# A change to a kernel

A Trainium2 kernel in Tile. Each change is traced through the code before it is run; then its result is given, and at the end why.

## The reference

~~~python
import jax, jax.numpy as jnp
from jax import lax
import numpy as np
D_MODEL = 1024
BATCH = 1
SEQ = 1024
DEPTH = 1
POOL_WIDTH = 512
POOL_WINDOWS = (2, 4, 8, 16)
N_POOL_GROUPS = len(POOL_WINDOWS)
POOL_GROUP = POOL_WIDTH // N_POOL_GROUPS
N_Q_HEADS = 8
N_KV_HEADS = 2
HEAD_DIM = 64
Q_GROUP = N_Q_HEADS // N_KV_HEADS
Q_WIDTH = N_Q_HEADS * HEAD_DIM
KV_WIDTH = N_KV_HEADS * HEAD_DIM
WINDOW = 128
BLOCK = 128
N_BRANCHES = 2
IN_WIDTH = POOL_WIDTH + Q_WIDTH + 2 * KV_WIDTH + N_BRANCHES * D_MODEL
D_FF = ((8 * D_MODEL + 3 * 256 - 1) // (3 * 256)) * 256
EPS = 1e-6
kernel_name = "hybrid_pool_swa_gated_encoder"
def rms_norm(x, gain):
    xf = x.astype(jnp.float32)
    y = xf * lax.rsqrt(jnp.mean(xf * xf, axis=-1, keepdims=True) + EPS)
    return (y * gain.astype(jnp.float32)).astype(x.dtype)
def alibi_slopes():
    h = jnp.arange(1, N_Q_HEADS + 1, dtype=jnp.float32)
    return jnp.exp2(-8.0 * h / N_Q_HEADS)
def multiscale_pool(z, w_group, scale):
    B, S, _ = z.shape
    zf = z.astype(jnp.float32)
    cs = jnp.pad(jnp.cumsum(zf, axis=1), ((0, 0), (1, 0), (0, 0)))
    t = jnp.arange(S)
    outs = []
    for g, w in enumerate(POOL_WINDOWS):
        sl = slice(g * POOL_GROUP, (g + 1) * POOL_GROUP)
        lo = jnp.clip(t - w // 2, 0, S)
        hi = jnp.clip(t + w // 2, 0, S)
        csg = cs[..., sl]
        count = (hi - lo).astype(jnp.float32)[None, :, None]
        mean = (csg[:, hi] - csg[:, lo]) / count
        outs.append(mean - zf[..., sl])
    d = jnp.stack(outs, axis=2).astype(z.dtype)
    y = jnp.einsum("bsgc,gcd->bsgd", d, w_group).reshape(B, S, POOL_WIDTH)
    return y * scale
def band_blocks(t, nb):
    B = t.shape[0]
    t = jnp.pad(t, ((0, 0), (BLOCK, BLOCK), (0, 0), (0, 0)))
    t = t.reshape(B, nb + 2, BLOCK, N_KV_HEADS, HEAD_DIM)
    return jnp.concatenate([t[:, :-2], t[:, 1:-1], t[:, 2:]], axis=2)
def windowed_gqa(q, k, v, sink):
    B, S, _ = q.shape
    nb = S // BLOCK
    qb = (q * (HEAD_DIM ** -0.5)).reshape(B, nb, BLOCK, N_KV_HEADS, Q_GROUP, HEAD_DIM)
    kb = band_blocks(k.reshape(B, S, N_KV_HEADS, HEAD_DIM), nb)
    vb = band_blocks(v.reshape(B, S, N_KV_HEADS, HEAD_DIM), nb)
    scores = jnp.einsum("bnqhgd,bnkhd->bnhgqk", qb, kb).astype(jnp.float32)
    a = jnp.arange(BLOCK)[:, None]
    c = jnp.arange(3 * BLOCK)[None, :]
    absdist = jnp.abs(a - c + BLOCK)
    kpos = (jnp.arange(nb)[:, None] - 1) * BLOCK + jnp.arange(3 * BLOCK)[None, :]
    kvalid = (kpos >= 0) & (kpos < S)
    mask = (absdist <= WINDOW)[None, :, :] & kvalid[:, None, :]
    slopes = alibi_slopes().reshape(N_KV_HEADS, Q_GROUP)[:, :, None, None]
    scores = scores - slopes * absdist.astype(jnp.float32)
    scores = jnp.where(mask[None, :, None, None, :, :], scores, -jnp.inf)
    sink_l = sink.astype(jnp.float32).reshape(N_KV_HEADS, Q_GROUP)[:, :, None, None]
    m = jnp.maximum(jnp.max(scores, axis=-1, keepdims=True), sink_l)
    p = jnp.exp(scores - m)
    denom = jnp.sum(p, axis=-1, keepdims=True) + jnp.exp(sink_l - m)
    p = (p / denom).astype(v.dtype)
    out = jnp.einsum("bnhgqk,bnkhd->bnqhgd", p, vb)
    return out.reshape(B, S, Q_WIDTH)
def setup_inputs(seed: int = 0) -> dict:
    key = jax.random.key(seed)
    ks = jax.random.split(key, 16)
    f32 = jnp.float32
    def dense(k, shape, fan_in):
        return jax.random.normal(k, shape, f32) * (fan_in ** -0.5)
    def gain(k, shape):
        return 1.0 + 0.05 * jax.random.normal(k, shape, f32)
    return {
        "x": jax.random.normal(ks[0], (BATCH, SEQ, D_MODEL), f32),
        "norm_mix": gain(ks[1], (DEPTH, D_MODEL)),
        "w_in": dense(ks[2], (DEPTH, D_MODEL, IN_WIDTH), D_MODEL),
        "w_pool_group": dense(ks[3], (DEPTH, N_POOL_GROUPS, POOL_GROUP, POOL_GROUP), POOL_GROUP),
        "pool_scale": gain(ks[4], (DEPTH, POOL_WIDTH)),
        "sink": 0.5 * jax.random.normal(ks[5], (DEPTH, N_Q_HEADS), f32),
        "w_pool_branch": dense(ks[6], (DEPTH, POOL_WIDTH, D_MODEL), POOL_WIDTH),
        "w_attn_branch": dense(ks[7], (DEPTH, Q_WIDTH, D_MODEL), Q_WIDTH),
        "w_out": dense(ks[8], (DEPTH, D_MODEL, D_MODEL), D_MODEL),
        "norm_ffn": gain(ks[9], (DEPTH, D_MODEL)),
        "w_ffn_gate": dense(ks[10], (DEPTH, D_MODEL, D_FF), D_MODEL),
        "w_ffn_up": dense(ks[11], (DEPTH, D_MODEL, D_FF), D_MODEL),
        "w_ffn_down": dense(ks[12], (DEPTH, D_FF, D_MODEL), D_FF),
        "norm_final": gain(ks[13], (D_MODEL,)),
    }
def reference(x, norm_mix, w_in, w_pool_group, pool_scale, sink, w_pool_branch,
              w_attn_branch, w_out, norm_ffn, w_ffn_gate, w_ffn_up, w_ffn_down, norm_final):
    splits = [POOL_WIDTH,
              POOL_WIDTH + Q_WIDTH,
              POOL_WIDTH + Q_WIDTH + KV_WIDTH,
              POOL_WIDTH + Q_WIDTH + 2 * KV_WIDTH,
              POOL_WIDTH + Q_WIDTH + 2 * KV_WIDTH + D_MODEL]
    h = x
    for l in range(DEPTH):
        u = rms_norm(h, norm_mix[l])
        proj = u @ w_in[l]
        z_pool, q, k, v, g_pool, g_attn = jnp.split(proj, splits, axis=-1)
        y_pool = multiscale_pool(z_pool, w_pool_group[l], pool_scale[l]) @ w_pool_branch[l]
        y_attn = windowed_gqa(q, k, v, sink[l]) @ w_attn_branch[l]
        merged = jax.nn.sigmoid(g_pool) * y_pool + jax.nn.sigmoid(g_attn) * y_attn
        h = h + merged @ w_out[l]
        u = rms_norm(h, norm_ffn[l])
        h = h + (jax.nn.silu(u @ w_ffn_gate[l]) * (u @ w_ffn_up[l])) @ w_ffn_down[l]
    return rms_norm(h, norm_final)
_drawn_inputs = setup_inputs
def setup_inputs(seed=0):
    import zlib
    import numpy as np
    out = dict(_drawn_inputs(seed))
    spreads = {}
    factors = {'sink': 8.0}
    for name, (base, spread) in spreads.items():
        noise = np.random.default_rng([zlib.crc32(name.encode()), seed]).standard_normal(out[name].shape)
        drawn = base * np.exp(spread * noise) if base else spread * noise
        out[name] = __import__('jax').numpy.asarray(drawn.astype(out[name].dtype))
    for name, factor in factors.items():
        out[name] = (out[name] * factor).astype(out[name].dtype)
    return out
~~~

## The kernel

This version passes the check below. Parts that the changes do not touch are left out, as marked.

~~~python
# ... lines 1 to 4 stand in the diff
from concourse.masks import make_identity
from concourse._compat import with_exitstack
F32 = mybir.dt.float32
F32R = mybir.dt.float32r
I32 = mybir.dt.int32
AF = mybir.ActivationFunctionType
ALU = mybir.AluOpType
P = 128
S = 1024
D = 1024
KT = D // P
NT = S // P
HALF = 512
POOL_WINDOWS = (2, 4, 8, 16)
NH = 8
HD = 64
FF = 2816
NF = FF // P
EPS = 1e-6
# ... lines 24 to 28 left out
PAD = 8
SPILL = 14
TAIL = 4
STEPS = (0, 0, 1, 1, 1, 1, 1, 1, 1, 1, 2, 2, 1, 1, 2, 2, 2, 2, 2)
# ... lines 33 to 38 stand in the diff
                   w_attn_branch, w_out, norm_ffn, w_ffn_gate, w_ffn_up, w_ffn_down, norm_final, out):
    nc = tc.nc
    x, out = x[0], out[0]
    w_in, w_out = w_in[0], w_out[0]
    w_pb, w_ab = w_pool_branch[0], w_attn_branch[0]
    w_g, w_u, w_d = w_ffn_gate[0], w_ffn_up[0], w_ffn_down[0]
    const = ctx.enter_context(tc.tile_pool(name="const", bufs=1))
    wpool = ctx.enter_context(tc.tile_pool(name="wpool", bufs=1))
    psum = ctx.enter_context(tc.tile_pool(name="psum", bufs=8, space=bass.MemoryType.PSUM))
    dram = ctx.enter_context(tc.tile_pool(name="dram", bufs=1, space=bass.MemoryType.DRAM))
    h_dram = dram.tile([S, D], F32, name="h_dram")
# ... lines 50 to 53 left out
    p_dram = dram.tile([512, S], F32, name="p_dram")
    def bank(name="b"):
        return psum.tile([P, 512], F32, tag="b", name=name)
    def as32(t):
        return t.bitcast(F32)
    def split(src, hi, lo, scale=None, eng=None):
        if scale is None:
            ins = nc.scalar.copy(out=hi, in_=src)
            (eng or nc.vector).tensor_tensor(out=lo, in0=src, in1=as32(hi), op=ALU.subtract)
        else:
            ins = nc.scalar.activation(out=hi, in_=src, func=AF.Copy, scale=scale)
            nc.vector.scalar_tensor_tensor(out=lo, in0=src, scalar=scale, in1=as32(hi),
                                           op0=ALU.mult, op1=ALU.subtract)
        return ins.ins
    specs, ready = [], []
    state = {"used": 0}
    def raw_tile():
        return wpool.tile([P, 1024], F32, tag="raw", bufs=4, name="raw")
    def load_cols(w, k0, c0, width=256):
        raw = raw_tile()[:, :4 * width].rearrange("p (k c) -> p k c", c=width)
        nc.sync.dma_start(out=raw, in_=w[k0 * P:(k0 + 4) * P, c0:c0 + width].rearrange("(k p) c -> p k c", p=P))
        return raw
    def split_chunk(src, eng=None):
        hi = wpool.tile([P, 512], F32R, tag="whi", bufs=4, name="whi")
        lo = wpool.tile([P, 512], F32R, tag="wlo", bufs=4, name="wlo")
        if len(src.shape) == 3:
            split(src, hi.rearrange("p (k c) -> p k c", c=P), lo.rearrange("p (k c) -> p k c", c=P), eng=eng)
        else:
            split(src, hi, lo, eng=eng)
        return hi, lo
    def ahead(n):
        for _ in range(n):
            if len(ready) < len(specs):
                ready.append(specs[len(ready)]())
    def weights():
        i = state["used"]
        if i == len(ready):
            ahead(1)
        state["used"] = i + 1
        got, ready[i] = ready[i], None
        return got
    ORDER = ("P1", "P2", "P5", "P6", "P7", "P3", "P4")
    A_OF = {"P1": "A11", "P2": "A12", "P3": "S4", "P4": "A22", "P5": "S1", "P6": "S2", "P7": "S3"}
# ... lines 97 to 104 left out
        (b11, b12), (b21, b22) = blocks[unit]
# ... lines 106 to 121 left out
    def queue_products(sequence, columns, kinds, eng_of=lambda unit: None):
        for unit, prod in sequence:
            specs.append(lambda unit=unit, prod=prod: block_weights(
                *columns(unit), unit, prod, kinds.get(unit, "whole"), eng_of(unit)))
    psb, sb = {}, {}
    def product(unit, prod, combos, tile_of, dest, result, cols=slice(0, HALF), w=None):
        wh, wl = w or weights()
        key = (unit, BANK[prod])
        opening = prod not in ("P2", "P3", "P4")
        if opening and key not in psb:
            psb[key] = bank(BANK[prod])
        ps = psb[key][:, cols]
        hi, lo = combos[A_OF[prod]]
# ... lines 135 to 139 left out
        add = dict(op=ALU.add)
        if prod == "P1":
            if (unit, "s1") not in sb:
                sb[unit, "s1"] = tile_of("s1", unit)
# ... lines 144 to 151 left out
            nc.vector.tensor_tensor(out=sb[unit, "s1"], in0=ps, in1=sb[unit, "s1"], **add)
        elif prod == "P7":
            t = tile_of("t3", unit)
            nc.vector.tensor_tensor(out=t, in0=ps, in1=sb[unit, "s1"], **add)
# ... lines 156 to 160 left out
            nc.vector.tensor_tensor(out=out, in0=ps, in1=sb[unit, "s1"], **add)
# ... lines 162 to 164 left out
            nc.vector.tensor_tensor(out=out, in0=ps, in1=sb[unit, "s1"], **add)
            result(unit, 1, 0, out)
    def mm3(ps, wh, wl, xh, xl, first, last):
        nc.tensor.matmul(ps, wh, xh, start=first, stop=False)
        nc.tensor.matmul(ps, wh, xl, start=False, stop=False)
        nc.tensor.matmul(ps, wl, xh, start=False, stop=last)
# ... lines 171 to 173 left out
    mhalf = const.tile([P, 1], F32, name="mhalf")
# ... lines 175 to 179 left out
    nsink = const.tile([P, NH], F32, name="nsink")
    psc = const.tile([P, 4], F32, name="psc")
    def rstd_of(ssq, pool):
        ms = pool.tile([P, 1], F32, tag="ms", bufs=2, name="ms")
        nc.vector.tensor_scalar(out=ms, in0=ssq, scalar1=1.0 / D, scalar2=EPS, op0=ALU.mult, op1=ALU.add)
        rstd = pool.tile([P, 1], F32, tag="rstd", bufs=2, name="rstd")
        nc.gpsimd.tensor_tensor(out=rstd, in0=ms, in1=mhalf, op=ALU.pow)
        return rstd
# ... lines 188 to 194 left out
    def half_of(half):
        return slice(half * HALF, (half + 1) * HALF)
# ... lines 197 to 199 left out
    deferred = ["q23", ("g", 6), ("g", 7)]
    kinds = {u: "early" for u in early_units}
    kinds.update({u: "deferred" for u in deferred})
    sequence = [(u, p) for i in range(2) for p in ORDER[:2] for u in early_units[2 * i:2 * i + 2]]
    sequence += [(u, p) for p in ORDER[2:] for u in early_units[:2]]
    sequence += [(u, p) for u in early_units[2:] for p in ORDER[2:]]
# ... lines 206 to 212 stand in the diff
    combos = {}
    a1 = [big.tile([P, 8, HALF], F32R, tag="big", name="a1") for _ in range(2)]
    for i, name in enumerate(("A11", "A12")):
        combos[name] = tuple(t[:, 4 * i:4 * i + 4] for t in a1)
# ... lines 217 to 224 stand in the diff
    vv = {}
    def in_dest(unit, row, col):
        if unit in ("z01", "z23"):
            g = 2 * (unit == "z23") + col
            return zt[g][:, PAD + row * HALF:PAD + (row + 1) * HALF]
        return None
    def in_result(unit, row, col, src):
        sl = half_of(row)
# ... lines 233 to 239 stand in the diff
                nc.scalar.copy(out=in_dest(unit, 0, 0), in_=src)
        elif unit == "q23":
            out = src
            if (row, col) == (0, 0):
                out = in_tile("c11", unit)
                nc.scalar.copy(out=out, in_=src)
# ... lines 246 to 260 left out
    def use_v(row, src):
        ps = bank("vtp")
        for i in range(4):
            nc.tensor.transpose(out=ps[:, i * P:(i + 1) * P], in_=src[:, i * P:(i + 1) * P], identity=ident)
        pv = ps.rearrange("p (b g d) -> p b g d", b=4, g=2)
# ... lines 266 to 275 left out
    def in_product(unit, prod, **kw):
        product(unit, prod, combos, in_tile, in_dest, in_result, **kw)
    xin = tc.alloc_tile_pool(name="xin", bufs=1)
    xts = []
    def load_x(t):
        xt = xin.tile([P, D], F32, tag="xt", bufs=3, name="xt")
# ... lines 282 to 287 left out
    def block_columns(t, u):
        ts = slice((t % 4) * P, (t % 4 + 1) * P)
# ... lines 290 to 300 left out
        u1, u2 = u[:, half_of(0)], u[:, half_of(1)]
# ... lines 302 to 316 left out
        xt = xts[t]
        junk = xin.tile([P, D], F32, tag="junk", bufs=1, name="junk")
        ssq = xin.tile([P, 1], F32, tag="ssq", bufs=2, name="ssq")
# ... lines 320 to 327 left out
        rstd = rstd_of(ssq, xin)
# ... lines 329 to 351 left out
    later.append(tc.alloc_tile_pool(name="st2", bufs=1, side="right"))
# ... lines 353 to 383 left out
    def windows(g):
# ... lines 385 to 393 left out
        lo = PAD - win // 2
# ... lines 395 to 411 left out
        for half in range(2):
            yield
            sl = half_of(half)
            ps = bank("gm")
            mm3(ps, wg_hi[:, g], wg_lo[:, g], d_hi[:, sl], d_lo[:, sl], True, True)
            p = zp.tile([P, HALF], F32, tag="p", bufs=2, name="p")
            nc.scalar.activation(out=p, in_=ps, func=AF.Copy, scale=psc[:, g:g + 1])
# ... lines 419 to 425 stand in the diff
            z_tile(2 * (unit == "z23"))
            z_tile(2 * (unit == "z23") + 1)
        if jobs and next(jobs[0], "end") == "end":
            jobs.pop(0)
        if prod == "P1" and unit == "kv":
# ... lines 431 to 436 left out
            for g in range(2):
                kkh[g] = att.tile([P, S], F32R, tag="kkh", bufs=2, name="kkh")
                kkl[g] = att.tile([P, S], F32R, tag="kkl", bufs=2, name="kkl")
            for h in range(4):
                qq[h] = att.tile([P, S], F32R, tag="qq", bufs=4, name="qq")
        in_product(unit, prod)
        ahead(1)
# ... lines 444 to 453 stand in the diff
            def chunk(j, s, box=box):
                if s == 0:
                    box["r"] = load_cols(w, 0, j * P)
                return split_chunk(box["r"][:, :, s * P:(s + 1) * P], nc.gpsimd)
            for s in range(2):
                specs.append(lambda j=j, s=s, chunk=chunk: chunk(j, s))
    queue_maps(w_pb)
# ... lines 461 to 466 stand in the diff
    def load_branch(src, hi, lo, halves_=(0, 1)):
        for h in halves_:
            for t in (0, 2):
                raw = raw_tile().rearrange("p (t q) -> p t q", t=2)
                nc.sync.dma_start(out=raw, in_=src[t * P:(t + 2) * P, half_of(h)].rearrange("(t p) q -> p t q", p=P))
                split(raw, hi[:, t:t + 2, half_of(h)], lo[:, t:t + 2, half_of(h)])
    def load_gate(pool, j, half):
        gt = pool.tile([P, HALF], F32, tag="sg", bufs=4, name="sg")
        nc.sync.dma_start(out=gt, in_=g_dram[j * P:(j + 1) * P, half_of(half)])
        return gt
    def branch(w, hi, lo, sl):
        ps = bank("br")
        for k in range(4):
# ... lines 480 to 487 stand in the diff
        for i in range(2):
            qq[4 + 2 * h + i] = (att2 if h == 0 else att).tile([P, S], F32R, tag="qq", bufs=2 if h == 0 else 4,
                                                             name="qq")
        for half in range(2):
            use_q(2 + h, half_of(half), raw[:, half_of(half)])
    sm = tc.alloc_tile_pool(name="sm", bufs=1)
    def bias_of(g):
        bias = sm.tile([P, 4, 3 * P], F32, tag="bias", bufs=2, name="bias")
        for i in range(4):
            nc.vector.scalar_tensor_tensor(out=bias[:, i], in0=dist, scalar=-(2.0 ** -(4 * g + i + 1)), in1=far,
                                           op0=ALU.mult, op1=ALU.add)
        return bias
    def scores(g, n, bias):
        j0, j1 = max(0, n - 1), min(NT - 1, n + 1)
        nj = j1 - j0 + 1
        W, c0 = nj * P, (j0 - n + 1) * P
        keys = slice(j0 * P, j0 * P + W)
        s = sm.tile([P, 4, 3 * P], F32, tag="s", bufs=3, name="s")
        mx = sm.tile([P, 4], F32, tag="mx", bufs=3, name="mx")
        for i in range(4):
            ps = bank("sc")
            q = qq[4 * g + i][:, n * P:(n + 1) * P]
            nc.tensor.matmul(ps[:, :W], q, kkh[g][:, keys], start=True, stop=False)
            nc.tensor.matmul(ps[:, :W], q, kkl[g][:, keys], start=False, stop=True)
            nc.vector.tensor_tensor_reduce(out=s[:, i, :W], in0=ps[:, :W], in1=bias[:, i, c0:c0 + W], scale=1.0,
# ... lines 513 to 525 stand in the diff
        for i in range(4):
            (nc.gpsimd if i in POOL_HEADS else nc.vector).tensor_scalar(
                out=s[:, i, :W], in0=s[:, i, :W], scalar1=den[:, i:i + 1], scalar2=None, op0=ALU.mult)
        return g, n, j0, nj, s
    def probs(unit):
        g, n, j0, nj, s = unit
        pt = []
        for jj in range(nj):
            ps = bank("pt")
# ... lines 535 to 542 stand in the diff
    def values(unit, pt):
        g, n, j0, nj, s = unit
        ps = bank("pv")
        for jj in range(nj):
# ... lines 547 to 555 stand in the diff
            nc.vector.tensor_tensor(out=at[o * HD:(o + 1) * HD], in0=a[:, :, o], in1=b[:, :, o], op=ALU.add)
        nc.sync.dma_start(
            out=a_dram[2 * g * P:(2 * g + 2) * P, n * P:(n + 1) * P].rearrange("(t p) q -> p t q", p=P), in_=at)
    units = [(g, n) for g in range(2) for n in range(NT)]
    pool_steps = [(0, j, half) for j in range(KT) for half in range(2)]
    pool_steps += [(1, j, half) for half in range(2) for j in range(KT)]
    held, brs = {}, []
    def branch_step():
        b, j, half = pool_steps.pop(0)
        sl = half_of(half)
        if b == 0:
            if half == 0:
                held["w"] = weights()
            pool, hi, lo = pp, p_hi, p_lo
            if not merged:
                merged.extend(big.tile([P, KT, HALF], F32, tag="big", name="merged") for _ in range(2))
        else:
            if not brs:
                pp.release()
                brs.append(tc.alloc_tile_pool(name="br", bufs=1, side="right"))
# ... lines 576 to 579 left out
            pool, hi, lo = brs
        gt = load_gate(pool, b * KT + j, half)
        ps = branch(held["w"], hi, lo, sl)
        if b == 0:
            nc.vector.tensor_tensor(out=merged[half][:, j], in0=ps, in1=gt, op=ALU.mult)
        else:
            nc.vector.tensor_tensor(out=gt, in0=ps, in1=gt, op=ALU.mult)
            nc.gpsimd.tensor_tensor(out=merged[half][:, j], in0=merged[half][:, j], in1=gt, op=ALU.add)
        if b == 1 or half == 1:
            ahead(1)
# ... lines 590 to 596 stand in the diff
        if len(valued) > 1 or (valued and i >= len(units)):
            values(*valued.pop(0))
        for _ in range(STEPS[i]):
# ... lines 600 to 649 stand in the diff
            if t < 4:
# ... lines 651 to 683 stand in the diff
    f_seq = [(m_, j, p) for j in range(EARLY) for p in ORDER[:2] for m_ in range(2)]
    f_seq += [(m_, 0, p) for p in ORDER[2:] for m_ in range(2)]
# ... lines 686 to 692 stand in the diff
            a11, a12, a21, a22 = (merged[r][:, 4 * i + k] for r in range(2) for i in range(2))
            s = a22
            if name == "S1":
                nc.vector.tensor_tensor(out=s, in0=a21, in1=s, op=ALU.add)
            elif name == "S2":
                nc.gpsimd.tensor_tensor(out=s, in0=s, in1=a11, op=ALU.subtract)
            elif name == "S3":
                s = a21
                nc.vector.tensor_tensor(out=s, in0=a11, in1=s, op=ALU.subtract)
            elif name == "S4":
                nc.gpsimd.tensor_tensor(out=s, in0=a12, in1=s, op=ALU.subtract)
            split(s, hi, lo)
# ... lines 705 to 757 stand in the diff
    kept = {}
    sig = {}
    early_tiles = {tag: early.tile([P, HALF], F32, name=tag) for tag in ("s1g", "s1u")}
    late_pools = []
    def ff_tile(tag, unit):
        if tag == "c11":
            return in_tile(tag, unit)
        tag += "gu"[unit[1]]
        if not late_pools:
# ... lines 767 to 775 stand in the diff
        late_pools.extend((second, tc.alloc_tile_pool(name="ff", bufs=1)))
    def ff_result(unit, row, col, src):
        m_, j = unit[1:]
        f = 2 * j + col
        if m_ == 0:
            out = ff_tile("c11", unit) if (row, col) == (0, 0) else src
# ... lines 782 to 785 left out
        if f >= SPILL:
            i = (f - SPILL) // 4
            if i not in kept:
                kept[i] = big.tile([P, 4, S], F32, tag="big", name="act")
            nc.vector.tensor_tensor(out=kept[i][:, (f - SPILL) % 4, half_of(row)], in0=src, in1=g, op=ALU.mult)
        else:
# ... lines 792 to 798 stand in the diff
            u_block("A22")
            u_block("S1")
            made |= set(("A22", "S1"))
        if name not in made:
            u_block(name)
# ... lines 804 to 810 stand in the diff
        if (unit, prod) == f_seq[-1]:
            specs.append(down[0])
    late_pools[1].release()
    late_pools[0].release()
    first.release()
    early.release()
    spilled = tc.alloc_tile_pool(name="spilled", bufs=1, side="right")
    for f in [12, 10] + list(range(0, 10, 2)):
# ... lines 819 to 821 left out
        if f == 10:
            load_down(0, 0, 8, "P1")
            load_down(0, 0, 10, "P1")
    gain3 = const.tile([P, D], F32, tag="gain", bufs=1, name="gain_fin")
    nc.scalar.dma_start(out=gain3, in_=norm_final.rearrange("(o d) -> o d", o=1).partition_broadcast(P))
    dn = tc.alloc_tile_pool(name="dn", bufs=1)
# ... lines 828 to 844 stand in the diff
        nc.vector.scalar_tensor_tensor(out=o[t][:, cs], in0=o[t][:, cs], scalar=rstd, in1=gain3[:, cs],
                                       op0=ALU.mult, op1=ALU.mult)
        nc.gpsimd.dma_start(out=out[t * P:(t + 1) * P, cs], in_=o[t][:, cs])
# ... lines 848 to 854 stand in the diff
        elif prod == "P5":
            add_to(4 + t, 1, ps)
# ... lines 857 to 863 stand in the diff
        elif prod == "P6":
            nc.vector.tensor_tensor(out=s1[t], in0=ps, in1=s1[t], op=ALU.add)
# ... lines 866 to 912 stand in the diff
_INS = ["x", "norm_mix", "w_in", "w_pool_group", "pool_scale", "sink", "w_pool_branch", "w_attn_branch", "w_out",
        "norm_ffn", "w_ffn_gate", "w_ffn_up", "w_ffn_down", "norm_final"]
_OUTS = [((1, S, D), "float32")]
def kernel(**inputs):
    import numpy as _np
# ... lines 918 to 923 left out
    for name in _INS:
        a = _np.ascontiguousarray(inputs[name])
        arrays[f"in_{name}_dram"] = a
        args.append(nc.dram_tensor(f"in_{name}_dram", a.shape, _mybir.dt.from_np(a.dtype), kind="ExternalInput").ap())
    for i, (shape, dtype) in enumerate(_OUTS):
        dt = _mybir.dt.from_np(_np.dtype(dtype))
        args.append(nc.dram_tensor(f"out_{i}_dram", shape, dt, kind="ExternalOutput").ap())
# ... lines 931 to 933 left out
    got = tuple(r.results[0][f"out_{i}_dram"] for i in range(len(_OUTS)))
    return got[0]
~~~

## The check

Each version is built for the chip and then run in the instruction-level simulator with its race detector on. The run must end, and the outputs must be finite and agree with the reference within bounds. A version can fail by a data race, a semaphore race, a deadlock, NaN or inf, wrong values, a read of memory that it has not written, or a refusal by the build. The simulator fills memory that was never written with NaN and refuses most reads of bytes that still belong to an earlier tile. Tile gives a tile its slot at its first write; tiles of one tag take their slots in the order in which the code first writes them, while other ready work may be reordered; a deadlock over slots is found when the kernel is built.

## Change 1, to the kernel above

~~~diff
--- before.py
+++ after.py
@@ -1,4 +1,4 @@
-from contextlib import ExitStack
+from contextlib import ExitStack, contextmanager
 import concourse.bass as bass
 import concourse.tile as tile
 from concourse import mybir
@@ -33,6 +33,7 @@
 LAG = 3
 P_AT = 1
 BIAS_AT = 5
+LAST = (2, 0, 1) + 13 * (0,)
 POOL_HEADS = (2, 3)
 @with_exitstack
 def encoder_kernel(ctx, tc, x, norm_mix, w_in, w_pool_group, pool_scale, sink, w_pool_branch,
@@ -206,7 +207,7 @@
     for u in ("z01", "z23", ("g", 4), ("g", 5), "kv", "q01"):
         sequence += [(u, p) for p in ORDER]
     sequence += [(u, p) for u in deferred for p in ORDER if p != "P2"]
-    sequence += [(u, "P2") for u in deferred]
+    sequence += [(u, "P2") for u in deferred[1:] + deferred[:1]]
     queue_products(sequence, lambda u: (w_in, UNITS[u]), kinds)
     big = tc.alloc_tile_pool(name="big", bufs=2, side="right")
     u_rest = tc.alloc_tile_pool(name="u_rest", bufs=1, side="right")
@@ -217,8 +218,10 @@
     for name in ("S1", "S2", "S3", "S4", "A22"):
         combos[name] = tuple(u_rest.tile([P, 4, HALF], F32R, name="%s_%s" % (name, p)) for p in ("hi", "lo"))
     st = tc.alloc_tile_pool(name="st", bufs=1, side="right")
-    later = []
+    later, smp_pool, sigmoids = [], [], []
     def in_tile(tag, unit):
+        if tag == "c11" and smp_pool:
+            return smp_pool[0].tile([P, HALF], F32, tag="ptl", bufs=3, name="c11")
         pool = const if tag == "c11" else st if tag == "s1" else later[0]
         return pool.tile([P, HALF], F32, tag=tag, bufs={"s1": 4, "c11": 1}.get(tag, 2), name=tag)
     zt, qq, kkh, kkl = {}, {}, {}, {}
@@ -233,7 +236,7 @@
         if unit[0] == "g":
             j = 2 * unit[1] + col
             out = in_tile("c11", unit) if (row, col) == (0, 0) else src
-            nc.scalar.activation(out=out, in_=src, func=AF.Sigmoid)
+            sigmoids.append(nc.scalar.activation(out=out, in_=src, func=AF.Sigmoid).ins)
             nc.sync.dma_start(out=g_dram[j * P:(j + 1) * P, sl], in_=out)
         elif unit in ("z01", "z23"):
             if (row, col) == (0, 0):
@@ -419,7 +422,8 @@
             nc.gpsimd.dma_start(out=p_dram[g * P:(g + 1) * P, sl], in_=p)
     att = None
     jobs = []
-    for i, (unit, prod) in enumerate(sequence):
+    last = sequence[-len(deferred):]
+    for i, (unit, prod) in enumerate(sequence[:-len(deferred)]):
         if i < NT:
             continue
         if prod == "P1" and unit in ("z01", "z23"):
@@ -444,10 +448,9 @@
         for g, after in enumerate((("z01", "P4"), ("z01", "P4"), ("z23", "P4"), ("z23", "P4"))):
             if (unit, prod) == after:
                 jobs.append(windows(g))
-        if (unit, prod) == sequence[-len(deferred) - 1]:
-            later[0].release()
-            st.release()
-            u_rest.release()
+    later[0].release()
+    st.release()
+    u_rest.release()
     def queue_maps(w):
         for j in range(0, KT, 2):
             box = {}
@@ -461,6 +464,7 @@
     for _ in range(2):
         queue_maps(w_ab)
     pp = tc.alloc_tile_pool(name="pp", bufs=1, side="right")
+    p_hi, p_lo = [pp.tile([P, 4, S], F32R, name=n) for n in ("p_hi", "p_lo")]
     merged = []
     def halves(pool, names):
         return [pool.tile([P, 4, S], F32R, name=n) for n in names]
@@ -480,8 +484,16 @@
             c = slice(k * P, (k + 1) * P)
             mm3(ps, w[0][:, c], w[1][:, c], hi[:, k, sl], lo[:, k, sl], k == 0, k == 3)
         return ps
-    p_hi, p_lo = halves(pp, ("p_hi", "p_lo"))
+    smp = tc.alloc_tile_pool(name="smp", bufs=1)
+    smp_pool.append(smp)
     att2 = tc.alloc_tile_pool(name="att2", bufs=1)
+    marks = []
+    @contextmanager
+    def behind(i, which=(0, 1)):
+        with ExitStack() as stack:
+            for w in which:
+                stack.enter_context(tc.issue_after(marks[i][w]))
+            yield
     def load_q(h):
         raw = raw_tile()
         nc.sync.dma_start(out=raw, in_=q_dram[h * P:(h + 1) * P, :])
@@ -513,13 +525,17 @@
                                            scalar=NEG, op0=ALU.add, op1=ALU.max, accum_out=mx[:, i:i + 1])
         hs = slice(4 * g, 4 * g + 4)
         negm = sm.tile([P, 4], F32, tag="negm", bufs=3, name="negm")
-        nc.vector.scalar_tensor_tensor(out=negm, in0=mx, scalar=-1.0, in1=nsink[:, hs], op0=ALU.mult, op1=ALU.min)
+        ins = nc.vector.scalar_tensor_tensor(out=negm, in0=mx, scalar=-1.0, in1=nsink[:, hs], op0=ALU.mult,
+                                             op1=ALU.min)
+        marks.append([ins.ins])
         se = sm.tile([P, 4], F32, tag="se", bufs=3, name="se")
         nc.vector.tensor_tensor(out=se, in0=negm, in1=sink_b[:, hs], op=ALU.add)
         den = sm.tile([P, 4], F32, tag="den", bufs=3, name="den")
         for i in range(4):
-            nc.scalar.activation(out=s[:, i, :W], in_=s[:, i, :W], func=AF.Exp, bias=negm[:, i:i + 1],
-                                 accum_out=den[:, i:i + 1])
+            with tc.issue_after(sigmoids[-1]):
+                ins = nc.scalar.activation(out=s[:, i, :W], in_=s[:, i, :W], func=AF.Exp, bias=negm[:, i:i + 1],
+                                           accum_out=den[:, i:i + 1])
+        marks[-1].append(ins.ins)
         nc.scalar.activation(out=se, in_=se, func=AF.Exp)
         nc.vector.tensor_tensor(out=den, in0=den, in1=se, op=ALU.add)
         nc.vector.reciprocal(out=den, in_=den)
@@ -535,8 +551,8 @@
             for i in range(4):
                 nc.tensor.transpose(out=ps[:, i * P:(i + 1) * P], in_=s[:, i, jj * P:(jj + 1) * P],
                                     identity=ident)
-            hi = sm.tile([P, 512], F32R, tag="pth", bufs=3, name="pth")
-            lo = sm.tile([P, 512], F32R, tag="ptl", bufs=3, name="ptl")
+            hi = smp.tile([P, 512], F32R, tag="pth", bufs=3, name="pth")
+            lo = smp.tile([P, 512], F32R, tag="ptl", bufs=3, name="ptl")
             split(ps, hi, lo)
             pt.append((hi, lo))
         return pt
@@ -547,9 +563,9 @@
             v = vv[0][:, j0 + jj, g].rearrange("p a d -> p (a d)")
             nc.tensor.matmul(ps, v, pt[jj][0], start=jj == 0, stop=False)
             nc.tensor.matmul(ps, v, pt[jj][1], start=False, stop=jj == nj - 1)
-        low = in_tile("c11", None)[:HD]
+        low = const.tile([P, HALF], F32, tag="c11", bufs=1, name="low")[:HD]
         nc.scalar.copy(out=low, in_=ps[HD:])
-        at = sm.tile([P, 2, P], F32, tag="at", bufs=2, name="at")
+        at = smp.tile([P, 2, P], F32, tag="at", bufs=2, name="at")
         a = ps[:HD].rearrange("p (t b q) -> p t b q", t=2, b=2)
         b = low.rearrange("p (t b q) -> p t b q", t=2, b=2)
         for o in range(2):
@@ -590,7 +606,8 @@
     scored, valued, biases = [], [], []
     for i in range(len(units) + LAG):
         if i == P_AT:
-            load_branch(p_dram, p_hi, p_lo)
+            with behind(P_AT - 1, (0,)):
+                load_branch(p_dram, p_hi, p_lo)
         if len(scored) >= LAG or (scored and i >= len(units)):
             u = scored.pop(0)
             valued.append((u, probs(u)))
@@ -600,50 +617,144 @@
             branch_step()
         if i < len(units):
             g, n = units[i]
-            if i in (0, BIAS_AT):
-                biases.append(bias_of(len(biases)))
+            if i == 0:
+                biases.append(bias_of(0))
+            elif i == BIAS_AT:
+                with behind(i - 2):
+                    biases.append(bias_of(1))
+            for _ in range(LAST[i]):
+                in_product(*last.pop(0))
+                ahead(1)
             if i in (4, 8):
-                load_q(i // 4 - 1)
+                with behind(i - 1):
+                    load_q(i // 4 - 1)
             scored.append(scores(g, n, biases[g]))
     while valued:
         values(*valued.pop(0))
     sm.release()
     att2.release()
+    smp_pool.clear()
+    smp.release()
     att.release()
+    def operands_of(w, rows, nk, a_block, pool, w_eng=None, beside=None):
+        raws = {}
+        def load(i, c, k, prod):
+            n = min(2, nk - k)
+            f = rows[i][k]
+            raws[i, c, prod, k] = raw_tile().rearrange("p (f c) -> p f c", f=2)
+            nc.sync.dma_start(out=raws[i, c, prod, k][:, :n],
+                              in_=w[f * P:(f + n) * P, half_of(c)].rearrange("(f p) c -> p f c", p=P))
+        def block(i, c, k, prod):
+            if k % 2 == 0 and (i, c, prod, k) not in raws:
+                load(i, c, k, prod)
+            return raws[i, c, prod, k - k % 2][:, k % 2]
+        def operands(prod, k):
+            (a11, a21), (a12, a22) = [[a_block(i, r, k) for r in range(2)] for i in range(2)]
+            sub = ALU.subtract
+            if prod == "P1":
+                a, b = a11, block(0, 0, k, prod)
+            elif prod == "P5":
+                a = pool[0].tile([P, HALF], F32, tag="sum", bufs=2, name="sum")
+                nc.vector.tensor_tensor(out=a, in0=a21, in1=a22, op=ALU.add)
+                b, b11 = block(0, 1, k, prod), block(0, 0, k, prod)
+                nc.gpsimd.tensor_tensor(out=b, in0=b, in1=b11, op=sub)
+            elif prod == "P2":
+                a, b = a12, block(1, 0, k, prod)
+            elif prod == "P7":
+                a, b = a21, a11
+                nc.vector.tensor_tensor(out=a21, in0=a11, in1=a21, op=sub)
+                b22, b12 = block(1, 1, k, prod), block(0, 1, k, prod)
+                nc.gpsimd.tensor_tensor(out=b, in0=b22, in1=b12, op=sub)
+            elif prod == "P6":
+                a, b = a21, a11
+                nc.vector.tensor_tensor(out=a, in0=a22, in1=a, op=sub)
+                nc.gpsimd.tensor_tensor(out=b, in0=b, in1=block(0, 0, k, prod), op=ALU.add)
+            elif prod == "P4":
+                a, b = a22, block(1, 0, k, prod)
+                nc.gpsimd.tensor_tensor(out=b, in0=b, in1=a11, op=sub)
+            else:
+                a, b = a12, block(1, 1, k, prod)
+                nc.vector.tensor_tensor(out=a, in0=a12, in1=a21, op=sub)
+            if not pool:
+                return split_chunk(b) + split_chunk(a)
+            ah = pool[0].tile([P, HALF], F32R, tag="ah", bufs=4, name="ah")
+            al = pool[0].tile([P, HALF], F32R, tag="al", bufs=4, name="al")
+            ins = split(a, ah, al)
+            if beside is not None:
+                beside(prod, k, ins)
+            return split_chunk(b, w_eng) + (ah, al)
+        return load, operands
+    def block_products(order, shared, nk, tails, done, after=lambda prod, t: None):
+        groups = {}
+        for prod in order:
+            opening = prod not in shared
+            ps = groups[prod] = [bank("dn%d" % t) for t in range(4)] if opening else groups[shared[prod]]
+            def accumulate(k, t, got):
+                wh, wl, ah, al = got
+                ts = slice(t * P, (t + 1) * P)
+                for e, (at, wt) in enumerate(((ah, wh), (ah, wl), (al, wh))):
+                    nc.tensor.matmul(ps[t], at[:, ts], wt, start=opening and k == 0 and e == 0,
+                                     stop=k == nk - 1 and e == 2, skip_group_check=not opening)
+            late = tails.get(prod, 1)
+            for k in range(nk - late):
+                got = weights()
+                for t in range(4):
+                    accumulate(k, t, got)
+                ahead(1)
+            tail = [weights() for _ in range(late)]
+            for t in range(4):
+                for i in range(late):
+                    accumulate(nk - late + i, t, tail[i])
+                if prod in tails:
+                    done(prod, t, ps[t])
+                    after(prod, t)
+            ahead(late)
+            if prod not in tails:
+                for t in range(4):
+                    done(prod, t, ps[t])
     first = tc.alloc_tile_pool(name="first", bufs=1)
     combos = {}
     for name in ("A11", "A12"):
         combos[name] = tuple(first.tile([P, 4, HALF], F32R, name="%s_%s" % (name, s)) for s in ("hi", "lo"))
-    wo_a = tc.alloc_tile_pool(name="wo_a", bufs=1)
-    WO_A = 2
-    wo = [tuple(wo_a.tile([P, D], F32R, name="wo%d_%s" % (k, s)) for s in ("hi", "lo")) for k in range(WO_A)]
-    def prep_wo(k):
-        raw = raw_tile()
-        nc.sync.dma_start(out=raw, in_=w_out[k * P:(k + 1) * P, :])
-        split(raw, *wo[k])
+    op = tc.alloc_tile_pool(name="op", bufs=1)
     gain2 = const.tile([P, D], F32, tag="gain", bufs=1, name="gain_ffn")
     nc.scalar.dma_start(out=gain2, in_=norm_ffn[0:1, :].partition_broadcast(P))
-    def split_merged(t, parts=1):
-        mh = wo_a.tile([P, KT, P], F32R, tag="mh", bufs=2, name="mh")
-        ml = wo_a.tile([P, KT, P], F32R, tag="ml", bufs=2, name="ml")
-        for i in range(parts):
-            ks = slice(i * KT // parts, (i + 1) * KT // parts)
-            split(merged[t // 4][:, ks, (t % 4) * P:(t % 4 + 1) * P], mh[:, ks], ml[:, ks])
-        return mh, ml
+    WO_ORDER = ("P1", "P2", "P5", "P7", "P6", "P3", "P4")
+    NO = KT // 2
+    _, wo_operands = operands_of(w_out, (range(NO), range(NO, KT)), NO,
+                                 lambda i, r, k: merged[r][:, NO * i + k], [op], nc.gpsimd)
+    for prod in WO_ORDER:
+        for k in range(NO):
+            specs.append(lambda prod=prod, k=k: wo_operands(prod, k))
     while pool_steps:
-        if len(pool_steps) in (4, 2):
-            prep_wo(2 - len(pool_steps) // 2)
         branch_step()
-    m = split_merged(0, 2)
     brs[0].release()
     early = tc.alloc_tile_pool(name="early", bufs=1, side="right")
-    op = tc.alloc_tile_pool(name="op", bufs=1)
-    wo += [tuple(op.tile([P, D], F32R, name="wo%d_%s" % (k, s)) for s in ("hi", "lo")) for k in range(WO_A, KT)]
-    def load_x2(t):
-        xt = op.tile([P, D], F32, tag="xt", bufs=2, name="xt2")
-        nc.sync.dma_start(out=xt, in_=x[t * P:(t + 1) * P, :])
-        return xt
-    def finish(u2, t):
+    ot = tc.alloc_tile_pool(name="ot", bufs=1)
+    o = []
+    for t in range(NT):
+        o.append(ot.tile([P, D], F32, tag="o", bufs=NT, name="o"))
+        nc.sync.dma_start(out=o[t], in_=x[t * P:(t + 1) * P, :])
+    p1 = [op.tile([P, HALF], F32, name="p1_%d" % t) for t in range(4)]
+    ssq = ot.tile([P, 2, NT], F32, name="ssq2")
+    pend = []
+    def add_to(t, c, src, eng=None):
+        (eng or nc.vector).tensor_tensor(out=o[t][:, half_of(c)], in0=src, in1=o[t][:, half_of(c)], op=ALU.add)
+    def square(t, c, pool):
+        junk = pool.tile([P, HALF], F32, tag="junk", bufs=1, name="junk")
+        nc.scalar.activation(out=junk, in_=o[t][:, half_of(c)], func=AF.Square, accum_out=ssq[:, c, t:t + 1])
+    def rstd_row(t, pool):
+        tot = pool.tile([P, 1], F32, tag="tot", bufs=2, name="tot")
+        nc.vector.tensor_tensor(out=tot, in0=ssq[:, 0, t:t + 1], in1=ssq[:, 1, t:t + 1], op=ALU.add)
+        return rstd_of(tot, pool)
+    def second_norm(t):
+        nc.gpsimd.dma_start(out=h_dram[t * P:(t + 1) * P, :], in_=o[t])
+        rstd = rstd_row(t, ot)
+        u2 = ot.tile([P, D], F32, tag="u2", bufs=2, name="u2")
+        nc.vector.scalar_tensor_tensor(out=u2, in0=o[t], scalar=rstd, in1=gain2, op0=ALU.mult, op1=ALU.mult)
+        pend.append((u2, t))
+    def finish():
+        u2, t = pend.pop(0)
         ts = slice((t % 4) * P, (t % 4 + 1) * P)
         def emit(b, pv):
             nc.scalar.copy(out=merged[t // 4][:, 4 * b:4 * b + 4, ts], in_=pv)
@@ -651,33 +762,37 @@
                 hi, lo = combos["A1%d" % (b + 1)]
                 split(pv, hi[:, :, ts], lo[:, :, ts])
         transposed(u2, emit)
-    xt = load_x2(0)
-    for k in range(WO_A, KT):
-        prep_wo(k)
-    pend = None
-    for t in range(NT):
-        (mh, ml), hx = m, xt
-        if t + 1 < NT:
-            xt = load_x2(t + 1)
-            m = split_merged(t + 1)
-        ps = [bank("wo0"), bank("wo1")]
-        for k in range(KT):
-            wh, wl = wo[k]
-            for i, (mt, wt) in enumerate(((mh, wh), (mh, wl), (ml, wh))):
-                for n in range(2):
-                    nc.tensor.matmul(ps[n], mt[:, k], wt[:, half_of(n)],
-                                     start=k == 0 and i == 0, stop=k == KT - 1 and i == 2)
-        for n in range(2):
-            nc.vector.tensor_tensor(out=hx[:, half_of(n)], in0=ps[n], in1=hx[:, half_of(n)], op=ALU.add)
-        nc.gpsimd.dma_start(out=h_dram[t * P:(t + 1) * P, :], in_=hx)
-        u2 = op.tile([P, D], F32, tag="u2", bufs=2, name="u2")
-        ssq = op.tile([P, 1], F32, tag="ssq", bufs=2, name="ssq2")
-        nc.scalar.activation(out=u2, in_=hx, func=AF.Square, accum_out=ssq)
-        rstd = rstd_of(ssq, op)
-        nc.vector.scalar_tensor_tensor(out=u2, in0=hx, scalar=rstd, in1=gain2, op0=ALU.mult, op1=ALU.mult)
-        if pend is not None:
-            finish(*pend)
-        pend = (u2, t)
+    def wo_done(prod, t, ps):
+        if prod == "P1":
+            nc.scalar.copy(out=p1[t], in_=ps)
+        elif prod == "P2":
+            add_to(t, 0, ps)
+            square(t, 0, ot)
+        elif prod == "P5":
+            add_to(4 + t, 1, ps)
+            add_to(t, 1, ps)
+        elif prod == "P7":
+            add_to(4 + t, 1, ps)
+        elif prod == "P6":
+            nc.vector.tensor_tensor(out=p1[t], in0=ps, in1=p1[t], op=ALU.add)
+            add_to(t, 1, p1[t], nc.gpsimd)
+            add_to(4 + t, 0, p1[t])
+            add_to(4 + t, 1, p1[t], nc.gpsimd)
+            square(4 + t, 1, ot)
+        elif prod == "P3":
+            add_to(t, 1, ps)
+            square(t, 1, ot)
+        else:
+            add_to(4 + t, 0, ps)
+            square(4 + t, 0, ot)
+    def wo_after(prod, t):
+        if prod == "P4":
+            if t:
+                finish()
+            if t < 3:
+                second_norm(t + 1)
+        elif t == 3:
+            second_norm(0)
     EARLY = 2
     FU = [(m_, j) for j in range(NF // 2) for m_ in range(2)]
     f_kinds = {("f",) + u: "early" for u in FU[:2 * EARLY]}
@@ -686,7 +801,10 @@
     f_seq += [(m_, j, p) for j in range(1, NF // 2) for m_ in range(2) for p in ORDER[2 if j < EARLY else 0:]]
     f_seq = [(("f", m_, j), p) for m_, j, p in f_seq]
     queue_products(f_seq, lambda u: ((w_g, w_u)[u[1]], 2 * u[2] * P), f_kinds)
-    ahead(3)
+    block_products(WO_ORDER, {"P2": "P1", "P4": "P7"}, NO, {"P3": 2, "P4": 4}, wo_done, wo_after)
+    finish()
+    second_norm(4)
+    second_norm(5)
     def u_block(name):
         for k in range(4):
             hi, lo = (t[:, k] for t in combos[name])
@@ -705,53 +823,13 @@
     DN_ORDER = ("P1", "P5", "P2", "P7", "P6", "P4", "P3")
     NK = NF // 2
     ROWS = (list(range(SPILL, NF)) + list(range(NK + 1, SPILL)) + [NK], list(range(NK)))
-    acts, dn_pool, raws, down, o = {}, [], {}, [], []
-    def load_down(i, c, k, prod):
-        n = min(2, NK - k)
-        f = ROWS[i][k]
-        raws[i, c, prod, k] = raw_tile().rearrange("p (f c) -> p f c", f=2)
-        nc.sync.dma_start(out=raws[i, c, prod, k][:, :n],
-                          in_=w_d[f * P:(f + n) * P, half_of(c)].rearrange("(f p) c -> p f c", p=P))
-    def down_weights(i, c, k, prod):
-        if k % 2 == 0 and (i, c, prod, k) not in raws:
-            load_down(i, c, k, prod)
-        return raws[i, c, prod, k - k % 2][:, k % 2]
-    def down_operands(prod, k):
-        (a11, a21), (a12, a22) = [[acts[ROWS[i][k]][:, half_of(r)] for r in range(2)] for i in range(2)]
-        sub = ALU.subtract
-        if prod == "P1":
-            a, b = a11, down_weights(0, 0, k, prod)
-        elif prod == "P5":
-            a = dn_pool[0].tile([P, HALF], F32, tag="s1", bufs=2, name="dn_s1")
-            nc.vector.tensor_tensor(out=a, in0=a21, in1=a22, op=ALU.add)
-            b, b11 = down_weights(0, 1, k, prod), down_weights(0, 0, k, prod)
-            nc.gpsimd.tensor_tensor(out=b, in0=b, in1=b11, op=sub)
-        elif prod == "P2":
-            a, b = a12, down_weights(1, 0, k, prod)
-        elif prod == "P7":
-            a, b = a21, a11
-            nc.vector.tensor_tensor(out=a21, in0=a11, in1=a21, op=sub)
-            b22, b12 = down_weights(1, 1, k, prod), down_weights(0, 1, k, prod)
-            nc.gpsimd.tensor_tensor(out=b, in0=b22, in1=b12, op=sub)
-        elif prod == "P6":
-            a, b = a21, a11
-            nc.vector.tensor_tensor(out=a, in0=a22, in1=a, op=sub)
-            nc.gpsimd.tensor_tensor(out=b, in0=b, in1=down_weights(0, 0, k, prod), op=ALU.add)
-        elif prod == "P4":
-            a, b = a22, down_weights(1, 0, k, prod)
-            nc.gpsimd.tensor_tensor(out=b, in0=b, in1=a11, op=sub)
-        else:
-            a, b = a12, down_weights(1, 1, k, prod)
-            nc.vector.tensor_tensor(out=a, in0=a12, in1=a21, op=sub)
-        if prod == "P1" and k < 2:
-            return split_chunk(b) + split_chunk(a)
-        ah = dn_pool[0].tile([P, HALF], F32R, tag="ah", bufs=4, name="ah")
-        al = dn_pool[0].tile([P, HALF], F32R, tag="al", bufs=4, name="al")
-        ins = split(a, ah, al)
+    acts, dn_pool, down = {}, [], []
+    def load_h(prod, k, ins):
         if prod == "P5" and 2 <= k < 2 + NT:
             with tc.issue_after(ins):
                 nc.scalar.dma_start(out=o[k - 2], in_=h_dram[(k - 2) * P:(k - 1) * P, :])
-        return split_chunk(b) + (ah, al)
+    load_down, down_operands = operands_of(w_d, ROWS, NK, lambda i, r, k: acts[ROWS[i][k]][:, half_of(r)], dn_pool,
+                                           beside=load_h)
     for prod in DN_ORDER:
         for k in range(NK):
             down.append(lambda prod=prod, k=k: down_operands(prod, k))
@@ -767,9 +845,8 @@
             return early_tiles[tag]
         return late_pools[1].tile([P, HALF], F32, tag=tag, bufs=1 if tag[-1] == "u" else 2, name=tag)
     def open_late():
-        finish(*pend)
+        ot.release()
         op.release()
-        wo_a.release()
         second = tc.alloc_tile_pool(name="second", bufs=1)
         for name in ("S1", "S2", "S3", "S4", "A22"):
             combos[name] = tuple(second.tile([P, 4, HALF], F32R, name="%s_%s" % (name, s)) for s in ("hi", "lo"))
@@ -792,7 +869,11 @@
             nc.vector.tensor_tensor(out=g, in0=src, in1=g, op=ALU.mult)
             nc.gpsimd.dma_start(out=act_dram[f * P:(f + 1) * P, half_of(row)], in_=g)
     made = set(("A11", "A12"))
-    for unit, prod in f_seq:
+    for i, (unit, prod) in enumerate(f_seq):
+        if i < NT // 2:
+            finish()
+            if i < 2:
+                second_norm(6 + i)
         name = A_OF[prod]
         if unit[2] == 1 and not late_pools:
             open_late()
@@ -804,7 +885,7 @@
             made.add(name)
         product(unit, prod, combos, ff_tile, lambda *_: None, ff_result)
         ahead(1)
-        if len(ready) == len(specs) and not raws:
+        if len(ready) == len(specs) and not acts:
             acts.update({SPILL + f: kept[f // 4][:, f % 4] for f in range(NF - SPILL)})
             for k in range(0, 8, 2):
                 load_down(0, 0, k, "P1")
@@ -828,17 +909,10 @@
     dn_pool.append(dn)
     specs += down[1:]
     ahead(2)
-    o += [dn.tile([P, D], F32, tag="o", bufs=NT, name="o") for _ in range(NT)]
+    o = [dn.tile([P, D], F32, tag="o", bufs=NT, name="o") for _ in range(NT)]
     ssq = dn.tile([P, 2, NT], F32, name="ssq3")
-    def add_to(t, c, src, eng=None):
-        (eng or nc.vector).tensor_tensor(out=o[t][:, half_of(c)], in0=src, in1=o[t][:, half_of(c)], op=ALU.add)
-    def square(t, c):
-        junk = dn.tile([P, HALF], F32, tag="junk", bufs=1, name="junk3")
-        nc.scalar.activation(out=junk, in_=o[t][:, half_of(c)], func=AF.Square, accum_out=ssq[:, c, t:t + 1])
     def last_norm(t):
-        tot = dn.tile([P, 1], F32, tag="tot", bufs=2, name="tot")
-        nc.vector.tensor_tensor(out=tot, in0=ssq[:, 0, t:t + 1], in1=ssq[:, 1, t:t + 1], op=ALU.add)
-        rstd = rstd_of(tot, dn)
+        rstd = rstd_row(t, dn)
         nc.scalar.activation(out=o[t][:, :HALF], in_=o[t][:, :HALF], func=AF.Copy, scale=rstd)
         nc.sync.dma_start(out=out[t * P:(t + 1) * P, :HALF], in_=o[t][:, :HALF])
         cs = half_of(1)
@@ -848,7 +922,6 @@
     def use_gain(t):
         nc.gpsimd.tensor_tensor(out=o[t][:, :HALF], in0=o[t][:, :HALF], in1=gain3[:, :HALF], op=ALU.mult)
     s1 = [dn.tile([P, HALF], F32, name="p1_%d" % t) for t in range(4)]
-    groups = {}
     def done(prod, t, ps):
         if prod == "P1":
             nc.scalar.copy(out=s1[t], in_=ps)
@@ -857,7 +930,7 @@
             add_to(t, 1, ps)
         elif prod == "P2":
             add_to(t, 0, ps)
-            square(t, 0)
+            square(t, 0, dn)
             use_gain(t)
         elif prod == "P7":
             add_to(4 + t, 1, ps)
@@ -866,47 +939,17 @@
             add_to(t, 1, s1[t], nc.gpsimd)
             add_to(4 + t, 0, s1[t])
             add_to(4 + t, 1, s1[t])
-            square(4 + t, 1)
+            square(4 + t, 1, dn)
         elif prod == "P4":
             add_to(4 + t, 0, ps)
-            square(4 + t, 0)
+            square(4 + t, 0, dn)
             use_gain(4 + t)
             last_norm(4 + t)
         else:
             add_to(t, 1, ps)
-            square(t, 1)
+            square(t, 1, dn)
             last_norm(t)
-    for prod in DN_ORDER:
-        if prod == "P2":
-            ps = groups["P1"]
-        elif prod == "P4":
-            ps = groups["P7"]
-        else:
-            ps = [bank("dn%d" % t) for t in range(4)]
-        groups[prod] = ps
-        opening = prod not in ("P2", "P4")
-        def accumulate(k, t, got):
-            wh, wl, ah, al = got
-            ts = slice(t * P, (t + 1) * P)
-            for e, (at, wt) in enumerate(((ah, wh), (ah, wl), (al, wh))):
-                nc.tensor.matmul(ps[t], at[:, ts], wt, start=opening and k == 0 and e == 0,
-                                 stop=k == NK - 1 and e == 2, skip_group_check=not opening)
-        late = TAIL if prod == "P3" else 1
-        for k in range(NK - late):
-            got = weights()
-            for t in range(4):
-                accumulate(k, t, got)
-            ahead(1)
-        tail = [weights() for _ in range(late)]
-        for t in range(4):
-            for i in range(late):
-                accumulate(NK - late + i, t, tail[i])
-            if prod == "P3":
-                done(prod, t, ps[t])
-        ahead(1)
-        if prod != "P3":
-            for t in range(4):
-                done(prod, t, ps[t])
+    block_products(DN_ORDER, {"P2": "P1", "P4": "P7"}, NK, {"P3": TAIL}, done)
     dn.release()
     spilled.release()
     big.release()
~~~

### Trace

1. The hunks in diff order.
 - The import adds `contextmanager`, and `LAST = (2, 0, 1) + 13 * (0,)` is new.
 - The closing P2 products of the deferred units are rotated.
 - `in_tile("c11")` goes to `smp` tag `ptl` once that pool is open, and sigmoid instructions are recorded.
 - The main loop stops before the last three products. The releases of `later[0]`, `st` and `u_rest` follow the loop.
 - `p_hi`/`p_lo` are created earlier. `smp` takes over `pth`, `ptl` and `at`. `behind` and `marks` add ordering edges.
 - The attention loop runs `in_product(*last.pop(0))` per `LAST[i]`.
 - `operands_of` and `block_products` generalise the down projection and also serve `w_out`, with new pools `op` and `ot`.
 - `finish` now pops from `pend`. The first FFN steps call `finish` and `second_norm`.
 - The down-projection tail uses the shared helpers.

2. Order of the weight queue. `deferred = ["q23", ("g", 6), ("g", 7)]`, so `deferred[1:] + deferred[:1]` ends the sequence with g6 P2, g7 P2, q23 P2. `queue_products` appends the specs in that order, and `queue_maps(w_pb)` appends afterwards. Call the q23 P2 spec index N. Then g6 is N-2, g7 is N-1, and N+1 is the `w_pb` chunk for j=0, N+2 for j=1. `weights()` hands out `ready[state["used"]]` by call count alone; it knows no unit or name.

3. Trips of the attention loop. The printed body runs the branch loop, `for _ in range(STEPS[i]): branch_step()`, and only then `if i < len(units):` with `for _ in range(LAST[i]): in_product(*last.pop(0))`.
 - i=0: STEPS[0]=0 and LAST[0]=2. g6 and g7 take N-2 and N-1, which is right.
 - i=1: STEPS[1]=0 and LAST[1]=0. Nothing is taken.
 - i=2: STEPS[2]=1, so `branch_step()` runs first. `pool_steps.pop(0)` is (0, 0, 0), half is 0, and `held["w"] = weights()` takes N.
 - Still i=2: LAST[2]=1, so `in_product("q23", "P2")` runs with no `w`, and `wh, wl = w or weights()` takes N+1.

 So the two consumers receive each other's weights.

4. Could something realign the counter? `product` calls `weights()` unless `w` is passed, and `in_product(*last.pop(0))` passes two positional arguments only. `ahead` only fills `ready` in spec order. In `branch_step` the call sits at `if half == 0:` under `b == 0`, and the left-out lines of that function lie in the `else` arm. No printed line realigns it. From i=4 (j=1) the branch takes N+2, the correct chunk, so the damage is one swapped pair.

5. Consequences. `branch(held["w"], p_hi, p_lo, sl)` slices `w[0][:, c]` for four k blocks, and `split_chunk` tiles are [P, 512], so the map chunk also fits the product. The exact layout from `block_weights` is left out. Given that it hands out such tiles, nothing crashes. The j=0 block of `merged` for both halves (i=2 and i=3 use the same `held["w"]`) is the pool data times a column block of the input projection. The q23 quadrant (0, 0) is P1 plus A12 times a `w_pb` chunk. Both are finite and unrelated to the wanted values.

6. Does a slot cycle come first at build? `merged` needs the two `big` slots, held by `a1`, and `combos["A12"]` spans both tiles. The q23 P2 now reads A12 after the code that first writes `merged[0]`. That write waits for the release of `a1`, which depends on the q23 P2 matmuls. Those matmuls need A12, their already open PSUM bank, and chunk N+1. Chunk N+1 is made by ScalarE and GpSimd from a DMA, and needs no `merged` data. Of the four `whi` slots, N is held until i=3, while N+1 takes a slot freed by an older chunk. The "br" bank stays occupied but q23 P2 opens no bank. Other ready work may pass the blocked VectorE write, so no cycle shows.

7. `ptl` slots. The c11 tiles of g6, g7 and q23 take three `ptl` slots before the first `probs` at i=3 (LAG is 3). Each is written by ScalarE and its g versions are read by a DMA, so they free themselves. `smp_pool.append(smp)` stands before the attention loop, and `smp_pool.clear()` stands before the FFN calls `in_tile("c11", unit)`. This closes.

8. Ordering edges. `marks` gains one entry per `scores` call. At i=1 `behind(0, (0,))` finds entry 0; at i=5 `behind(3)` finds entry 3; at i=4 and 8 entries 3 and 7 exist. `sigmoids[-1]` is appended at i=0 before the exponentials, through g7's P2. Every edge points back in code order, so these edges form no ring among themselves.

9. `w_out` products. NO is 4, rows are 0-3 and 4-7, and a blocks are `merged[r][:, 4*i+k]`. P2 shares P1's banks after `done` copied them into `p1`. P4 shares P7's. P7, P6 and P3 rewrite a21, a21 and a12 in the order that S3, S2 and S4 need, and P4 reads the untouched a22. On the weight side P7 keeps B22-B12 in the a11 storage, P6 adds B11, and P4 subtracts that from B21. The matmuls write PSUM only and GpSimd touches SBUF only: in P6 both GpSimd additions read `p1[t]`, not `ps`, which respects the Trainium skill's PSUM page on GpSimd having no PSUM access.

10. `finish` trips. P3 at t=3 pushes 0. P4 pushes 1, 2, 3 and pops 0, 1, 2. The next call pops 3, then 4 and 5 are pushed. FFN i=0 pops 4 and pushes 6, i=1 pops 5 and pushes 7, and i=2 and 3 pop 6 and 7. All eight tiles are covered, with at most two u2 alive against `bufs=2`.

11. Weighing. The certain fault is the swap at i=2: it is fixed when the Python code is traced, so every schedule has it. The late read of A12 behind `merged` leaves a smaller chance of a slot deadlock at build, but step 6 finds no cycle. The forecast is finite outputs that miss the reference: one eighth of the pool branch and a quarter of the q23 projection are computed with the wrong weights.

Verdict before the run: it gives wrong values (chance of passing: 4 in 100).

### Result

The version gave wrong values.

~~~text
output 0 (1, 1024, 1024): relative error 2.084e-01 (under 2e-2 is asked for); farthest at (0, 684, 618): 2.3165018558502197 for 1.1837939023971558
~~~

## Trying a fix

Step 3 found it: the relative error of 2.084e-01 fits the swap of chunks N and N+1 at i=2, set off by `LAST = (2, 0, 1) + 13 * (0,)`. The repair must draw N for q23 before the first `branch_step()`; i=1, where STEPS is 0, does that.

~~~diff
--- before.py
+++ after.py
@@ -34,5 +34,5 @@
 P_AT = 1
 BIAS_AT = 5
-LAST = (2, 0, 1) + 13 * (0,)
+LAST = (2, 1) + 14 * (0,)
 POOL_HEADS = (2, 3)
 @with_exitstack
~~~

The counter now gives N-2 and N-1 at i=0, N to q23 at i=1, and N+1 to the branch at i=2. `LAST` keeps 16 entries. The c11 tiles still take three `ptl` slots before `probs`, and q23's reads of A12 now precede `merged` in the code. The remaining risk is a slot cycle among the `raw` tiles beside `load_branch` at i=1, or a second numeric fault hidden by the swap; both seem small. Chance of passing: 90 in 100.

The patched version passed the check.

The pass confirms the repair: the patch cures the fault, though it was not run on a chip. It gives up only q23's P2 standing at i=2, one trip later. "The repair must draw N for q23 before" is too strong: moving q23's spec behind the first map chunk would also realign the queue. The `LAST` loop still follows the `STEPS` loop, so retuning either tuple can swap draws again; changing that order is another place to mend.

## Why change 1 failed

`weights()` returns `ready[state["used"]]` by call count alone, so its consumers have to be traced in the order of the specs. The rule comes from the code. Before the change every product of `sequence` ran ahead of the attention loop, and so ahead of each branch step, which kept that order. The wrong operands are fixed in the emitted program, so a chip would multiply by the same wrong operands (not run).

The trace in hindsight. The forecast was right, and step 3 decided it. One slip, without effect on the verdict: step 1 calls `op` a new pool, but the old code already allocated a pool of that name and the diff moves it; `ot` is new. Step 5 rested on the left-out `block_weights` for the operand's layout, and said so. Step 11's doubt about a slot deadlock is settled: the failing version built and ran to an output, as step 6 argued. The result's worst row, 684, lies past row 511, where q23's quadrant ends, so that error comes from the branch half of the account.

To carry over. When calls that draw from a positional queue, or the queue's entries, are moved, list the draws in traced order through the last moved one and match each one to its queue entry, including the order of statements inside one trip.
